# A change to a kernel

A Trainium2 kernel in Tile. Each change is traced through the code before it is run; then its result is given, and at the end why.

## The inputs

From the reference program:

~~~python
D_MODEL = 1024
BATCH = 1
SEQ = 512
DEPTH = 2
GRID_W = 64
CTX_LEN = 256
EPS = 1e-6
CONV_DIM = 512
CONV_WIDTH = 31
MLSTM_HEADS = 4
MLSTM_QK = 64
MLSTM_V = 128
MLSTM_CHUNK = 64
AB_SIZES = (CONV_DIM, CONV_DIM, MLSTM_HEADS * MLSTM_QK, MLSTM_HEADS * MLSTM_QK,
            MLSTM_HEADS * MLSTM_V, MLSTM_HEADS * MLSTM_V, 4 * MLSTM_HEADS)
AB_IN = sum(AB_SIZES)
AB_OUT = CONV_DIM + MLSTM_HEADS * MLSTM_V
MLA_HEADS = 16
MLA_Q_LORA = 512
MLA_KV_LORA = 256
MLA_NOPE = 64
MLA_ROPE = 32
MLA_V = 64
MLA_QK = MLA_NOPE + MLA_ROPE
MLA_IN = MLA_Q_LORA + MLA_KV_LORA + MLA_ROPE
ROPE_BASE = 10000.0
ATTN_BLOCK = 128
FFN_DIM = 2816
FFN_CONV_WIDTH = 3
DA_HEADS = 4
DA_HEAD_DIM = 64
DA_V_DIM = 2 * DA_HEAD_DIM
DA_QK = 2 * DA_HEADS * DA_HEAD_DIM
DA_WIDTH = DA_HEADS * DA_V_DIM
DIL_GROUPS = ((128, 1), (512, 4), (2048, 16))
DB_HEADS = 8
DB_HEAD_DIM = 64
DB_WIDTH = DB_HEADS * DB_HEAD_DIM
N_BRANCH = 2
FFN_HIDDEN = -(-8 * D_MODEL // (3 * 256)) * 256
Q_BLOCK = 128
def setup_inputs(seed=0):
    out = dict(first_inputs(seed))
    for name, value in second_inputs(seed + 1).items():
        if name != "x":
            out[name + "_2"] = value
    return out
def setup_inputs(seed=0):
    import zlib
    import numpy as np
    out = dict(_drawn_inputs(seed))
    spreads = {}
    factors = {'ab_ln_b': 4.162,
     'mla_q_norm': 8.0,
     'mla_q_gain': 8.0,
     'mla_k_gain': 8.0,
     'ffn_conv_b': 4.343}
    for name, (base, spread) in spreads.items():
        noise = np.random.default_rng([zlib.crc32(name.encode()), seed]).standard_normal(out[name].shape)
        drawn = base * np.exp(spread * noise) if base else spread * noise
        out[name] = jnp.asarray(drawn.astype(out[name].dtype))
    for name, factor in factors.items():
        out[name] = (out[name] * factor).astype(out[name].dtype)
    return out
~~~

## The kernel

This version passes the check below. Parts that the changes do not touch are left out, as marked.

~~~python
import math
from contextlib import ExitStack, contextmanager
from itertools import chain
import numpy as np
import concourse.bass as bass
import concourse.tile as tile
import concourse.bacc as bacc
from concourse import mybir
from concourse.bass_utils import run_bass_kernel_spmd
F32 = mybir.dt.float32
F32R = mybir.dt.float32r
AF = mybir.ActivationFunctionType
# ... lines 13 to 15 left out
P = 128
# ... lines 17 to 201 left out
class Prog:
    def __init__(self, tc, I, dbg=None):
        self.tc, self.nc, self.I = tc, tc.nc, I
        self.dbg = dbg
        self.pins = []
        self.pinned = False
        self.marks = []
        self.cnt = self.cols = self.owed = 0
# ... lines 210 to 215 left out
    def dump(self, name, aps):
        if self.dbg is None or name not in self.dbg:
            return
        for i, ap in enumerate(aps):
# ... lines 220 to 226 left out
    def ps(self, tag="mm"):
        self.cnt += 1
        return self.psp.tile([P, 512], F32, name=f"ps_{tag}_{self.cnt}", tag=tag)
# ... lines 230 to 234 left out
        self.nc.sync.dma_start(t[:, :n], src)
        return t
    def weights(self, src, n=WC, lo=None):
        r = self.raw(src, n)
        h = self.tl(self.wp, [P, WC], "whi", F32R)
        l = self.tl(self.wp, [P, WC], "wlo", F32R)
        self.nc.scalar.copy(h[:, :n], r[:, :n])
        (lo or self.nc.vector).tensor_tensor(l[:, :n], r[:, :n], h[:, :n].bitcast(F32), ALU.subtract)
        return h, l
    def split(self, *a, **k):
        self.split_g(*a, **k)()
    def split_g(self, hi, lo, src, scale=None, bias=None):
        nc = self.nc
        if bias is not None:
            nc.scalar.activation(hi, src, AF.Identity, bias=bias)
            return lambda: nc.vector.scalar_tensor_tensor(lo, src, bias, hi.bitcast(F32), ALU.add, ALU.subtract)
        if scale is not None:
            nc.scalar.activation(hi, src, AF.Copy, scale=scale)
            return lambda: nc.vector.scalar_tensor_tensor(lo, src, scale, hi.bitcast(F32), ALU.mult, ALU.subtract)
        nc.scalar.copy(hi, src)
        return lambda: nc.vector.tensor_tensor(lo, src, hi.bitcast(F32), ALU.subtract)
    def pin(self, ins):
        if self.pinned:
            self.tc.keep_in_program_order(ins)
        return ins
    def by_parts(self, parts, units, cost, make, factor, loop):
        left, each = iter(()), 0
        self.pinned = True
        for a, b in parts:
            t, at = 0, self.LOOP
            for u in units:
                t += cost(a, b) / 2400
                while at + each / 2 < t + 0.4 and next(left, 0) != 0:
                    at += each
                make(u, a, b)
                at = max(at, t + 0.4) + each / 3
            next(left, None)
            R = factor(a, b)
            for _ in left:
                pass
            left, each = loop(R, a, b), (b - a) * 1.13 / 256
        for _ in left:
            pass
        self.pinned = False
    LOOP = 4.0
    def mm3(self, out, a, b, first, last):
        mm = self.nc.tensor.matmul
        mm(out, a[0], b[0], start=first, stop=False)
        mm(out, a[0], b[1], start=False, stop=False)
        mm(out, a[1], b[0], start=False, stop=last)
    def pe(self, ins):
        self.last_pe = ins
        return ins
    def mark(self):
        self.marks.append(self.last_pe)
        self.pins = [(0, self.marks[-self.LAG])] if len(self.marks) >= self.LAG else []
        self.run_t = 0
    LAG = 6
    def mm(self, out, w, x, **k):
        self.cols += x.shape[-1]
        if self.pins:
            self.run_t += x.shape[-1]
            if len(self.pins) > 1 and self.run_t >= self.pins[1][0]:
                self.pins.pop(0)
            t, ins = self.pins[0]
            if t + 12000 < self.run_t and not self.marks:
                self.pins = []
            elif t <= self.run_t:
                with self.tc.issue_after(ins.ins):
                    return self.nc.tensor.matmul(out, w, x, **k)
        return self.nc.tensor.matmul(out, w, x, **k)
    def fm_g(self, wts, rhs, segs, m=P, tag="mm", every=0):
        mm = self.mm
        outs = [self.ps(tag) for _ in segs]
        n = len(wts)
        for k, (wh, wl, c) in enumerate(wts):
            xh, xl = rhs[k]
            for (w, x, f, s) in (
                (wh, xh, k == 0, False), (wh, xl, False, False), (wl, xh, False, k == n - 1)
            ):
                for o, (lo, hi) in zip(outs, segs):
                    mm(o[:m, : hi - lo], w[:, c : c + m], x[:, lo:hi], start=f, stop=s)
            if every and (k + 1) % every == 0 and k + 1 < n:
                yield
        return outs
    def fmk_g(self, src, rhs, segs, tag="mm", every=0):
        wh, wl = self.weights(src)
        return (yield from self.fm_g([(wh, wl, P * k) for k in range(KD)], rhs, segs, P, tag, every))
    @staticmethod
    def whole(g):
        while True:
            try:
                next(g)
            except StopIteration as e:
                return e.value
    def fm(self, *a, **k):
        return self.whole(self.fm_g(*a, **k))
    def fmk(self, *a, **k):
        return self.whole(self.fmk_g(*a, **k))
    def tm(self, lhss, wts, n, tags=("mm",) * 2 + ("ml",) * 3 + ("st",)):
        mm = self.mm
        outs = [self.ps(t) for _, t in zip(lhss, tags)]
        for k, (wh, wl, c) in enumerate(wts):
            ws = slice(c, c + n)
            for o, lhs in zip(outs, lhss):
                ah, al = lhs[k]
                mm(o[:, :n], ah, wh[:, ws], start=(k == 0), stop=False)
                mm(o[:, :n], ah, wl[:, ws], start=False, stop=False)
                mm(o[:, :n], al, wh[:, ws], start=False, stop=(k == len(wts) - 1))
        return outs
    def rstd(self, blocks, dim, eps, name, more=None):
        nc = self.nc
        n = len(blocks)
        st = self.ps("st")
        for i, b in enumerate(blocks):
# ... lines 350 to 365 left out
    def over(self, cols, out, mat="I"):
        for i, c in enumerate(cols):
# ... lines 368 to 385 left out
    def factor(self, S, a, b):
        cols = [(i * P, i * P + P) for i in range((b - a) // P)]
        r = self.rstd([S[0][:, a + i : a + j] for i, j in cols], D, EPS, "x2", [S[1][:, i:j] for i, j in cols])
        one = self.last_mm
        R = self.ps("st")
        self.over([r[:, i : i + 1] for i in range(len(cols))], R)
        self.pins, self.run_t = [(self.PIN[0], one), (self.PIN[1], self.last_mm)], 0
# ... lines 393 to 407 left out
        ps = self.ps("ad")
# ... lines 409 to 429 left out
        ps = self.ps("ad")
# ... lines 431 to 456 left out
    def fill(self, us):
        self.owed += 2400 * us
        while self.owed > 0:
            if not self.step():
                self.owed = 0
    WAIT = 1
    def step(self):
        c = self.cols
        if next(self.side_work, 0) in (0, self.WAIT):
            return False
        self.owed -= self.cols - c
# ... lines 468 to 473 left out
    def first(self):
# ... lines 475 to 477 left out
        with tc.tile_pool(name="n0", bufs=2) as tp, tc.tile_pool(name="raw0", bufs=self.RAW0) as rp:
# ... lines 479 to 489 left out
            R = [self.ps("st") for _ in range(2)]
# ... lines 491 to 518 left out
        return hs, [[lat[i], c] for i, c in enumerate((ctx[0][:, :TC], ctx[1][:, :TC], ctx[0][:, TC:]))]
# ... lines 520 to 566 left out
    def mixer0(self, hs, made):
        nc, tc, I = self.nc, self.tc, self.I
        SEG = self.SEG
        with tc.tile_pool(name="m0a", bufs=1) as mp, tc.tile_pool(name="m0t", bufs=2) as tp:
            def pair():
# ... lines 572 to 583 left out
            def work():
# ... lines 585 to 587 left out
                for j in range(4):
                    if j == self.NORM:
                        yield from self.conv_norm(mp, accs, mixc)
                    t = pair()
# ... lines 592 to 600 left out
            for i in range(4):
                t = pair()
# ... lines 603 to 613 left out
            for tb, o in enumerate(os):
# ... lines 615 to 662 left out
    def conv_g(self, mp, j, hs, cw, made=None):
# ... lines 664 to 684 left out
        for c, w in enumerate(order):
# ... lines 686 to 703 left out
    def conv_norm(self, mp, accs, mix):
# ... lines 705 to 713 left out
        def both(cols):
            l, c = self.ps("st"), self.ps("st")
            self.over([cols[:, 2 + i : 3 + i] for i in range(4)], l)
            self.over([cols[:, i : i + 1] for i in range(2)], c)
            return l, c
        st = self.ps("st")
        for i, o in enumerate(offs):
# ... lines 721 to 757 left out
    def gates0(self, mp, tp, G16):
        nc = self.nc
        pt = self.ps("st")
        for tb in range(6):
            nc.tensor.transpose(pt[:, 16 * tb : 16 * tb + 16], G16[:, tb * P : tb * P + P], self.con("I")[:16, :16])
        gt = mp.tile([P, 6, 2, 2, 4], F32, name="gt")
        nc.scalar.copy(gt.rearrange("p t d x h -> p (t d x h)"), pt[:, :96])
# ... lines 765 to 788 left out
                o = self.ps("st")
# ... lines 790 to 806 left out
        for xi, src in enumerate((LI, LF, F_)):
            o = self.ps("st")
# ... lines 809 to 811 left out
        o = self.ps("st")
# ... lines 813 to 828 left out
    def mlstm(self, tp, q, k_, v1, gate, th):
# ... lines 830 to 834 left out
                l, c = self.ps("st"), self.ps("st")
# ... lines 836 to 845 left out
        for h in range(4):
# ... lines 847 to 850 left out
            for ib in range(6):
# ... lines 852 to 893 left out
                for d, (s, js) in enumerate(S):
# ... lines 895 to 908 left out
            def end(h=h, hs=hs, ss=ss):
                rs = self.rstd_of(ss, 6, 128, EPS, "l6")
                nc.vector.tensor_tensor(hs, hs, rs.unsqueeze(2).to_broadcast([P, 6, P]), ALU.mult)
                while len(th) <= h:
                    self.more(1)
                for (a, b), t in zip(self.SEG, th[h]):
                    pt = self.ps("st")
                    for i in range((b - a) // P):
                        nc.tensor.transpose(pt[:, i * P : i * P + P], hs[:, a // P + i, :], self.con("I"))
                    nc.vector.scalar_tensor_tensor(t, t, 1.0, pt[:, : b - a], ALU.add, ALU.mult)
        end()
    def conv_ffn(self, layer, hs, ctx, begin, sq, loop=None):
# ... lines 921 to 925 left out
        with tc.tile_pool(name=f"f{layer}", bufs=1) as fp:
# ... lines 927 to 933 left out
            for pi, kt in enumerate(PARTS):
# ... lines 935 to 992 left out
    def ffn_down(self, layer, hid, w, m2, segs, lo, after=None):
# ... lines 994 to 1008 left out
    def mixer1a(self, mp, hs):
        nc, tc, I = self.nc, self.tc, self.I
        SEG = self.SEG
        if True:
# ... lines 1013 to 1016 left out
            with tc.tile_pool(name="m1t", bufs=2) as tp, self.psums(5, 3):
                acc = self.tl(tp, [P, TA], "sqa")
                for k, os in enumerate(self.staged([I["m_ckv"][k] for k in range(2)], hs, True)):
# ... lines 1020 to 1029 left out
                pt = self.ps("st")
                for tb in range(6):
                    nc.tensor.transpose(pt[:, 32 * tb : 32 * tb + 32], kr[:, tb * P : tb * P + P], self.con("I")[:32, :32])
                k0 = self.tl(tp, [P, 6, 32], "k0")
                nc.scalar.copy(k0.rearrange("p t c -> p (t c)"), pt[:, :192])
# ... lines 1035 to 1038 left out
                for n in ("q", "k"):
                    tb_ = mp.tile([P, 4, 4, 16], F32, name=f"rt_{n}")
                    g = self.par(f"{n}_rope")
                    for i, (cs, lo) in enumerate((("mcos", 0), ("msin", 16), ("msin", 0), ("mcos", 16))):
# ... lines 1043 to 1053 left out
                    nc.vector.tensor_tensor(KR[:, 2:6, o : o + 16], KR[:, 2:6, o : o + 16], t1, op)
                acc = self.tl(tp, [P, TA], "sqa")
                for k in range(4):
                    (o,) = self.fmk(I["m_cq"][k], hs, SEG[:1])
                    self.split(cq[k][0], cq[k][1], o, scale=self.par("q_norm", k, k + 1))
                    if k == 0:
                        nc.scalar.activation(acc[:, :T], o, AF.Square)
                    else:
                        s = self.tl(tp, [P, TA], "sqt")
                        nc.scalar.activation(s[:, :T], o, AF.Square)
                        nc.gpsimd.tensor_tensor(acc[:, :T], acc[:, :T], s[:, :T], ALU.add)
                rq = self.rstd([acc[:, i * P : i * P + P] for i in range(4)], 512, EPS, "rq")
            self.lat = (cq, ckv, KR, krs, rc, rq, tabs)
    def mixer1b(self, m1, h2):
        nc, tc, I = self.nc, self.tc, self.I
        cq, ckv, KR, krs, rc, rq, tabs = self.lat
        if True:
            with tc.tile_pool(name="m1b", bufs=2) as tp, self.psums(2, 2, 2):
                new = [([], [], [], []) for _ in range(4)]
                turned = [([], []) for _ in range(4)]
                heads = [[] for _ in range(4)]
                nxt = []
                def make(qd):
                    q = self.mla_q(tp, qd, cq, rq, tabs["q"], *new[qd][2:])
                    kv = self.mla_kv(tp, qd, ckv, rc, KR, krs, *new[qd][:2])
                    if qd:
                        yield from q
                        yield from kv
                    else:
                        for n in (2, 1, 1, 1, 1):
                            for _ in range(n):
                                next(kv)
                            next(q, None)
                        nxt.append(make(1))
                        for _ in range(self.EARLY):
                            next(nxt[0])
                    yield from turn(qd, 0)
                def turn(qd, i):
                    return self.mla_turn(tp, new[qd][0], new[qd][2], 2 * i, turned[qd][i])
                def out(qd):
                    for mg in range(2):
                        w = self.weights(I["m_o"][mg * 4 + qd])
                        for di in range(4):
                            d = 4 * mg + di
                            (o,) = self.fm([(w[0], w[1], 512 * k + P * di) for k in range(2)], heads[qd], [(0, T)])
                            xs = self.xs(d, TC, TA)
                            nc.vector.scalar_tensor_tensor(xs, o, self.m(1, 2, d, 0), xs, ALU.mult, ALU.add)
                            yield
                def work():
                    for qd in range(4):
                        while self.at < qd:
                            yield self.WAIT
                        yield from turn(qd, 1)
                        if qd < 3:
                            yield from make(qd + 1) if qd else nxt[0]
                        if qd:
                            yield from out(qd - 1)
                def units():
                    for qd in range(4):
                        self.at = qd
                        for i in range(2):
                            self.until(lambda: len(turned[qd][i]) == 2)
                            if (qd, i) == (3, 0):
                                m1.close()
                                self.hp = h2.enter_context(tc.tile_pool(name="h2", bufs=16, side="right"))
# ... lines 1119 to 1125 stand in the diff
                    pass
                self.side_work = work()
                self.owed = 0
                self.attend(units())
                while self.step():
                    pass
                ohl = heads[3]
                ws = [self.weights(I["m_o"][mg * 4 + 3]) for mg in range(2)]
                st = self.turn(
                    1, 3, self.h_tiles(T), self.tl(tp, [P, TA], "p", bufs=4)[:, :T],
                    lambda: self.tl(tp, [P, 6, 256], "pT", bufs=3)[:, 0],
                )
                def unit(d, a, b):
                    w = ws[d // 4]
                    (o,) = self.fm([(w[0], w[1], 512 * k + P * (d % 4)) for k in range(2)], ohl, [(a - TC, b - TC)])
                    xs = self.xs(d, a, b)
                    self.pin(nc.vector.scalar_tensor_tensor(xs, o[:, : b - a], self.m(1, 2, d, 0), xs, ALU.mult, ALU.add))
                    self.turn_sq(st, d, a, b)
                self.by_parts(
                    [(TC + a, TC + b) for a, b in self.HALF], range(KD), lambda a, b: 6 * (b - a), unit,
                    lambda a, b: self.turn_factor(st, a, b), lambda R, a, b: self.turn_loop(st, R, a, b),
                )
                return st[2]
    EARLY = 3
    def mla_kv(self, tp, qd, ckv, rc, KR, krs, Ks, Vs):
        nc = self.nc
        w = self.weights(self.I["m_ukv"][qd])
        for tb in range(6):
            sl = slice(tb * P, tb * P + P)
            (o,) = self.tm([[(c[0][:, sl], c[1][:, sl]) for c in ckv]], [(w[0], w[1], 512 * k) for k in range(2)], 512)
            v = self.tl(tp, [P, 256], "V", bufs=12)
            nc.scalar.activation(v, o[:, 256:512], AF.Copy, scale=rc[:, tb : tb + 1])
            k = self.tl(tp, [P, 4, 96], "K", bufs=11)
            nc.vector.tensor_scalar_mul(
                k[:, :, 0:64], o[:, 0:256].rearrange("p (h c) -> p h c", h=4), rc[:, tb : tb + 1]
            )
            sq = self.tl(tp, [P, 4, 96], "qsq")
            nc.scalar.activation(sq[:, :, 0:64], k[:, :, 0:64], AF.Square)
            ss = self.small([P, 4], "kss")
            nc.vector.tensor_reduce(ss, sq[:, :, 0:64], AX.X, ALU.add)
            nc.vector.tensor_scalar(ss, ss, krs[:, tb : tb + 1], 1.0, ALU.add, ALU.mult)
            rk = self.rstd_of(ss, 4, 96, EPS, "k4")
            nc.gpsimd.tensor_tensor(k[:, :, 0:64], k[:, :, 0:64], rk.unsqueeze(2).to_broadcast([P, 4, 64]), ALU.mult)
            nc.gpsimd.tensor_tensor(
                k[:, :, 64:96], KR[:, tb].unsqueeze(1).to_broadcast([P, 4, 32]),
                rk.unsqueeze(2).to_broadcast([P, 4, 32]), ALU.mult,
            )
            Ks.append(k)
            Vs.append(v)
            yield
    def mla_q(self, tp, qd, cq, rq, tab, Qs, scs):
        nc = self.nc
        ws = [self.weights(self.I["m_uq"][qd * 2 + i], 768) for i in range(2)]
        for tb in range(4):
            sl = slice(tb * P, tb * P + P)
            (o,) = self.tm(
                [[(c[0][:, sl], c[1][:, sl]) for c in cq]],
                [(ws[k // 2][0], ws[k // 2][1], 384 * (k % 2)) for k in range(4)], 384,
            )
            q = self.tl(tp, [P, 4, 96], "Q", bufs=8)
            nc.scalar.activation(q.rearrange("p h c -> p (h c)"), o[:, :384], AF.Copy, scale=rq[:, tb : tb + 1])
            sq = self.tl(tp, [P, 4, 96], "qsq")
            nc.scalar.activation(sq, q, AF.Square)
            ss = self.small([P, 4], "kss")
            nc.vector.tensor_reduce(ss, sq, AX.X, ALU.add)
            r = self.rstd_of(ss, 4, 96, EPS, "k4")
            sc = self.tl(self.sm, [P, 2, 4], "qsc", bufs=8)
            nc.vector.tensor_scalar_mul(sc[:, 0], r, 96.0 ** -0.5)
            nc.vector.tensor_scalar_mul(sc[:, 1], r, -(96.0 ** -0.5))
            t = self.tl(tp, [P, 4, 4, 16], "rot", bufs=1)
            r1, r2 = q[:, :, 64:80], q[:, :, 80:96]
            for i, src in enumerate((r1, r2, r1, r2)):
                nc.gpsimd.tensor_tensor(t[:, i], src, tab[:, i, tb].unsqueeze(1).to_broadcast([P, 4, 16]), ALU.mult)
            nc.vector.tensor_tensor(r1, t[:, 0], t[:, 1], ALU.subtract)
            nc.vector.tensor_tensor(r2, t[:, 2], t[:, 3], ALU.add)
            Qs.append(q)
            scs.append(sc)
            yield
    def mla_turn(self, tp, K, Q, h0, out):
        nc = self.nc
        ident = self.con("I")
        for h in (h0, h0 + 1):
            kt = self.tl(tp, [96, TA], "kT", bufs=4)
            for a, n in ((0, 4), (4, 2)):
                pt = self.ps("st")
                for i in range(n):
                    nc.tensor.transpose(pt[:96, i * P : i * P + P], K[a + i][:, h, :], ident)
                dst, src = kt[:, a * P : (a + n) * P], pt[:96, : n * P]
                if a == 0:
                    nc.scalar.activation(dst, src, AF.Copy, scale=self.par("k_gain", rows=96))
                else:
                    nc.vector.tensor_scalar_mul(dst, src, self.par("k_gain", rows=96))
            qt = self.tl(tp, [96, T], "qT", bufs=4)
            pt = self.ps("st")
            for i in range(4):
                nc.tensor.transpose(pt[:96, i * P : i * P + P], Q[i][:, h, :], ident)
            nc.scalar.activation(qt, pt[:96], AF.Copy, scale=self.par("q_gain", rows=96))
# ... lines 1223 to 1228 stand in the diff
        ident = self.con("I")
        kT, qT = turned
        h = 2 * pair + i
        qb = 2 * g + qi
        s = self.psp.two()
        for c in range(2):
            pe(nc.tensor.matmul(
                s[:, c, :384], qT[:, qb * P : qb * P + P], kT[:, c * 384 : c * 384 + 384], start=True, stop=True
            ))
        mx = self.small([P, 1], "mx")
        nc.vector.tensor_reduce(mx, s[:, :, :384], AX.XY, ALU.max)
        nb = self.small([P, 1], "nb")
        nc.vector.tensor_tensor(nb, mx, qs[qb][:, 1, h : h + 1], ALU.mult)
        p = self.tl(tp, [P, TA], "p", bufs=4)
        sm = self.small([P, 1], "sm")
        nc.scalar.activation(
            p.rearrange("p (c n) -> p c n", c=2), s[:, :, :384], AF.Exp, bias=nb, scale=qs[qb][:, 0, h : h + 1],
            accum_out=sm,
        )
        rs = self.small([P, 1], "rsm")
        nc.vector.reciprocal(rs, sm)
        nc.vector.tensor_scalar_mul(p, p, rs)
        yield
        if qi == 0:
            if i == 0:
# ... lines 1254 to 1261 stand in the diff
            src = pt[:, : n * P].rearrange("p (k q) -> p k q", k=n)
            if (a == 0) == (qi == 0):
                nc.vector.tensor_copy(dst, src)
            else:
                nc.scalar.copy(dst, src)
        yield
        if (i, qi) != (1, 1):
            return
        if g == 0:
            out.append([self.tl(tp, [P, T], "mo", F32R, bufs=8) for _ in range(2)])
        o = self.ps()[:, :256]
        for kb in range(6):
            for c in range(2):
                pe(nc.tensor.matmul(
                    o[64 * c : 64 * c + 64], V[kb][:, 128 * pair + 64 * c : 128 * pair + 64 * c + 64],
                    pTs[c][:, kb, :], start=(kb == 0), stop=(kb == 5),
                ))
        qs_ = slice(g * 256, g * 256 + 256)
        self.split(out[pair][0][:, qs_], out[pair][1][:, qs_], o)
    HALF = ((0, 256), (256, 512))
    def pre(self, g, tile2, sq):
        xg = [[self.tl(self.xgp, [P, TX], "xg", F32R) for _ in range(2)] for _ in range(KD)]
        return g, xg, tile2, sq
    def pre_x(self, st, k, a, b):
        self.pre_part(st, k, a - TC, b - TC)
    def pre_part(self, st, k, a, b):
        low = self.pre_g(st, k, a, b)
        self.pin(low())
    def pre_g(self, st, k, a, b):
        nc = self.nc
        g, xg, acc, sq = st
        x = self.xl[k][:, a:b]
        low = self.split_g(xg[k][0][:, a:b], xg[k][1][:, a:b], x, scale=self.par(g, k, k + 1))
        if k == 0:
            nc.scalar.activation(acc[:, a:b], x, AF.Square)
        else:
            s = sq()
            nc.scalar.activation(s[:, : b - a], x, AF.Square)
            self.pin(nc.gpsimd.tensor_tensor(acc[:, a:b], acc[:, a:b], s[:, : b - a], ALU.add))
        return low
    def post_loop(self, ys, R, g, a, b, after):
        nc = self.nc
        low = None
        after_last = int(g == "ffn_post1")
        for k in range(KD):
            y, x = ys[k][:, a:b], self.xl[k][:, a:b]
            self.pin(nc.vector.scalar_tensor_tensor(y, y, self.par(g, k, k + 1), R[:, : b - a], ALU.mult, ALU.mult))
            self.pin((nc.gpsimd if k in self.XP[after_last] else nc.vector).tensor_tensor(x, x, y, ALU.add))
            before, low = low, after(k, a, b)
            if before:
                self.pin(before())
            yield
        if low:
            self.pin(low())
    XP = ((), (0, 2, 4, 6))
    def make_R(self, acc):
        r = self.rstd([acc[:, i * P : i * P + P] for i in range(4)], D, EPS, "x4")
        Rp = self.ps("st")
        self.over([r[:, i : i + 1] for i in range(4)], Rp)
        R = self.tl(self.xgp, [P, T], "R", bufs=1)
        self.nc.scalar.copy(R, Rp)
        return R
    def rope(self, ap, ps):
        nc = self.nc
        out = self.tl(ap, [P, T], "qk", bufs=self.QK)
        nc.scalar.copy(out, ps)
        sw = self.tl(ap, [P, T], "rsw", bufs=3)
        for a in (0, 64):
            nc.scalar.dma_start(sw[a : a + 32], out[a + 32 : a + 64])
            nc.scalar.dma_start(sw[a + 32 : a + 64], out[a : a + 32])
        nc.vector.tensor_tensor(out, out, self.CR, ALU.mult)
        nc.gpsimd.tensor_tensor(sw, sw, self.SR, ALU.mult)
        nc.vector.tensor_tensor(out, out, sw, ALU.add)
        return out
    QK = 11
    def mixer2(self, l, xg, acc, after):
# ... lines 1338 to 1347 left out
        with tc.tile_pool(name=f"ma{l}", bufs=2) as ap:
# ... lines 1349 to 1376 left out
                return gt
            def gates(d):
                for i in range(2):
                    yield from project(I[f"d_gt{l}"][2 * d + i], gts[d], gate)
            def stack(h):
                self.until(lambda: len(dq[h]) == 2)
                return self.stack(ap, four(h % 2, F32R), *dq[h])
            srcs = [I[f"d_qk{l}"][i] for i in range(8)]
            qk = {}
            for i, (o,) in enumerate(self.staged(srcs[:3], xg)):
                dq[i // 2].append(rope(o))
            def work():
                yield from project(srcs[3], dq[1], rope)
                yield from self.values(ap, l, 0, xg, nat, r, 0, va)
                for i in range(4, 8):
                    yield from project(srcs[i], dq[i // 2], rope)
                yield from self.values(ap, l, 1, xg, win, r, 8, vw)
                yield from self.values(ap, l, 2, xg, cls, r, 4, v1)
                for i in range(24):
                    if i == 8:
                        yield from self.values(ap, l, 3, xg, cls, r, 4, v2)
                    yield from project(I[f"l_qk{l}"][i], lq[i // 6], rope)
                for d in range(3):
                    yield from gates(d)
            def units():
                for h in range(4):
                    for qb in range(4):
                        if (h, qb) == (3, 3):
                            self.until(lambda: len(lq[0]) == 6)
                        yield 1, self.FILL[0], self.diff_unit(ap, h, qb, qk[h], va, lam, of[h], sub)
                        if (h, qb) == (0, 1):
                            qk[1] = stack(1)
                        if qb == 3 and h < 2:
                            qk[h + 2] = stack(h + 2)
                        elif qb == 3:
                            t = four(h % 2)
                            if h == 2:
                                nc.sync.dma_start(t, I["dmask"])
                                qk["dm"] = t
                            else:
                                of.extend(t[:, i] for i in range(4))
                for hp in range(4):
                    pT = []
                    for u in range(8):
                        if u == self.READY:
                            self.until(lambda: hp == 3 or len(lq[hp + 1]) == 6)
                        yield 2, self.FILL[1 + (hp > 0)], self.dil_unit(
                            ap, hp, u // 4, u % 4, lq[hp], (vw, v1, v2), qk["dm"], of[4 + hp], pT
                        )
            self.side_work = work()
            self.owed = 0
            self.fill(self.FILL[3][0])
            qk[0] = stack(0)
            self.fill(self.FILL[3][1])
            self.attend(units())
            self.side(999)
            mg = self.merge(ap, l, gates, gts, of)
            ys = [self.tl(ap, [P, T], "v", bufs=12) for _ in range(KD)]
            S = [self.tl(ap, [P, T], "rsw", bufs=3), None]
            def made(o, d, a, b):
                self.add_sq(S, d, o, a, lambda: self.tl(ap, [P, T], "p", bufs=4))
                nc.scalar.copy(ys[d][:, a:b], o)
            for d in range(5):
                (o,) = self.fmk(I[f"d_wo{l}"][d], mg, [(0, T)])
                made(o, d, 0, T)
            ws = [self.weights(I[f"d_wo{l}"][d]) for d in range(5, KD)]
            st = self.pre(
                f"ffn_pre{l}", self.tl(ap, [P, T], "rsw", bufs=3), lambda: self.tl(ap, [P, T], "p", bufs=4)
            )
            def unit(d, a, b):
                w = ws[d - 5]
                (o,) = self.fm([(w[0], w[1], P * k) for k in range(KD)], mg, [(a, b)])
                made(o[:, : b - a], d, a, b)
            self.by_parts(
                self.HALF, range(5, KD), lambda a, b: 24 * (b - a), unit, lambda a, b: self.factor(S, a, b),
                lambda R, a, b: self.post_loop(ys, R, f"mix_post{l}", a, b, lambda *q: self.pre_g(st, *q)),
            )
            return after(*st[1:3])
    def until(self, cond):
        while not cond():
            self.step()
    def merge(self, ap, l, gates, gts, of):
        nc, I = self.nc, self.I
        o2 = []
        for k in range(8):
            tags = ("v", 12) if k < 6 else ("qk", self.QK)
            hl = [self.tl(ap, [P, T], tags[0], F32R, bufs=tags[1]) for _ in range(2)]
            self.split(hl[0], hl[1], of[k])
            o2.append(hl)
        lows = [self.tl(ap, [P, 4, T], "pT", F32R) for _ in range(2)]
        rest = self.tl(ap, [P, 4, T], "of", F32R, bufs=1)
        mg = []
        for d in range(KD):
            wh, wl = self.weights(I[f"d_wab{l}"][d])
            g = gts[d]
            for i in range(2):
                (q,) = self.fm([(wh, wl, P * k) for k in range(4 * i, 4 * i + 4)], o2[4 * i : 4 * i + 4], [(0, T)])
                nc.vector.scalar_tensor_tensor(g[i], g[i], 1.0, q, ALU.add, ALU.mult)
            nc.gpsimd.tensor_tensor(g[0], g[0], g[1], ALU.add)
            hl = [self.tl(ap, [P, T], "od", F32R, bufs=4) if d < 4 else rest[:, d - 4], lows[d // 4][:, d % 4]]
            self.split(hl[0], hl[1], g[0], scale=0.5)
            mg.append(hl)
            if d + 3 < KD:
                self.whole(gates(d + 3))
        return mg
    def lam(self, ap, l):
        nc = self.nc
        p = self.tl(ap, [P, 2, 2, 64], "p", bufs=4)
        nc.sync.dma_start(p.rearrange("p a b c -> p (a b c)"), self.I["lam"][l])
# ... lines 1486 to 1488 left out
        nc.vector.tensor_reduce(s, t, AX.X, ALU.add)
        nc.scalar.activation(s, s, AF.Exp)
        out = self.small([P, 1], "lam")
        init = 0.8 - 0.6 * math.exp(-0.3 * l)
        nc.vector.tensor_tensor(out, s[:, 1:2], s[:, 0:1], ALU.subtract)
        nc.vector.tensor_scalar_add(out, out, -init)
        return out
    def values(self, ap, l, vi, xg, blocks, r, r0, out):
        nc = self.nc
        mm = self.mm
        outs = [self.ps() for _ in blocks]
        for c in range(4):
            wh, wl = self.weights(self.I[f"d_v{l}"][4 * vi + c])
            for kk in range(2):
                k = 2 * c + kk
                ws = slice(512 * kk, 512 * kk + 512)
                for o, block in zip(outs, blocks):
                    xh, xl = block(xg[k][0]), block(xg[k][1])
                    mm(o, xh, wh[:, ws], start=(k == 0), stop=False)
                    mm(o, xh, wl[:, ws], start=False, stop=False)
                    mm(o, xl, wh[:, ws], start=False, stop=(k == KD - 1))
                if k < KD - 1:
                    yield
        for i, o in enumerate(outs):
            v = self.tl(ap, [P, T], "v", bufs=12)
            if i % 2:
                nc.scalar.activation(v, o, AF.Copy, scale=r[:, r0 + i : r0 + i + 1])
            else:
                nc.vector.tensor_scalar_mul(v, o, r[:, r0 + i : r0 + i + 1])
            out.append(v)
        yield
    def stack(self, ap, t, q, k):
        nc = self.nc
        halves = (slice(0, 64), slice(64, 128))
        def swapped(src):
            sw = self.tl(ap, [P, T], "rsw", bufs=3)
            for c, r in enumerate(halves):
                self.SWQ(sw[halves[1 - c]], src[r])
            return sw
        qt, kt = t[:, :2], t[:, 2:]
        kl = self.tl(ap, [P, T], "qk", F32R, bufs=self.QK)
        for src, to in ((k, kt), (q, qt)):
            sw = swapped(src)
            for c, r in enumerate(halves):
                nc.scalar.copy(to[r, c], src[r])
                o = halves[1 - c]
                if src is k:
                    nc.gpsimd.tensor_copy(to[o, c], sw[o])
                    nc.vector.tensor_tensor(kl[r], k[r], to[r, c].bitcast(F32), ALU.subtract)
                else:
                    nc.scalar.copy(to[o, c], sw[o])
                    nc.vector.tensor_tensor(to[o, c], sw[o], to[o, c].bitcast(F32), ALU.subtract)
        return qt, kt, kl
    FILL = ((1.2, 3.7, 1.2, 1.2), (3.5, 2.2, 1.2), (2, 1.2, 0.7), (4, 12))
    READY = 5
    def attend(self, units):
        now, late = [], None
        def stage(u):
            next(u, 0)
            self.mark()
        def retire(fill):
            nonlocal late
            u = now.pop(0)
            stage(u)
            self.fill(fill[1])
            stage(u)
            if late:
                stage(late)
            late = u
            self.fill(fill[2])
        for ahead, fill, u in units:
            stage(u)
            if len(fill) > 3:
                self.fill(fill[3])
                stage(u)
            now.append(u)
            self.fill(fill[0])
            if len(now) > ahead:
                retire(fill)
        while now:
            retire(fill)
        next(late, 0)
        self.marks, self.pins = [], []
    def diff_unit(self, ap, h, qb, qk, va, lam, of, sub):
        nc, pe = self.nc, self.pe
        mm, ident = nc.tensor.matmul, self.con("I")
        q, k, kl = qk
        sl = slice(qb * P, qb * P + P)
        sm = self.small([P, 2], "dsm")
        ps_, s_ = [], []
        for c in range(2):
            s = self.ps("st")
            s_.append(s)
            r = slice(64 * c, 64 * c + 64)
            pe(mm(s, q[:, c, sl], k[:, c], start=True, stop=False))
            pe(mm(s, q[r, c, sl], kl[r], start=False, stop=True))
            mx = self.small([P, 1], "mx")
            nc.vector.tensor_reduce(mx, s, AX.X, ALU.max)
            nc.vector.tensor_scalar_mul(mx, mx, -0.125)
            p = self.tl(ap, [P, T], "p", bufs=4)
            nc.scalar.activation(p, s, AF.Exp, bias=mx, scale=0.125, accum_out=sm[:, c : c + 1])
            ps_.append(p)
            if c == 0:
                yield
        rs = self.small([P, 2], "drs")
        nc.vector.reciprocal(rs, sm)
        nc.vector.tensor_tensor(rs[:, 1:2], rs[:, 1:2], lam, ALU.mult)
        nc.vector.tensor_scalar_mul(ps_[1], ps_[1], rs[:, 1:2])
        nc.vector.scalar_tensor_tensor(ps_[0], ps_[0], rs[:, 0:1], ps_[1], ALU.mult, ALU.add)
        yield
        if qb == 0:
            self.aT = self.tl(ap, [P, 4, 4, P], "pT")
            self.ss = self.small([P, 4], "dss")
        aT, ss = self.aT, self.ss
        for kb in range(4):
            pe(nc.tensor.transpose(s_[0][:, kb * P : kb * P + P], ps_[0][:, kb * P : kb * P + P], ident))
        nc.scalar.copy(aT[:, qb].rearrange("p k q -> p (k q)"), s_[0])
        yield
        self.until(lambda: len(va) == 4)
        o = s_[1][:, :P]
        for kb in range(4):
            pe(mm(o, aT[:, qb, kb], va[kb][:, h * P : h * P + P], start=(kb == 0), stop=(kb == 3)))
        nc.scalar.copy(of[:, sl], o)
        nc.scalar.activation(ps_[0][:, :P], o, AF.Square, accum_out=ss[:, qb : qb + 1])
        self.spare = s_[0]
        if qb < 3:
            return
        r = self.rstd_of(ss, 4, P, 1e-5, "d4")
# ... lines 1617 to 1619 left out
        pt = self.spare if h < 3 else self.ps("st")
        for i in range(4):
            pe(nc.tensor.transpose(pt[:, i * P : i * P + P], ov[:, i], ident))
        nc.scalar.activation(of, pt, AF.Copy, scale=sub)
    def dil_unit(self, ap, hp, c, b, t, vs, dm, of, pTs):
# ... lines 1625 to 1628 left out
        s = self.ps("st")
# ... lines 1630 to 1657 left out
        o = self.ps("st")
# ... lines 1659 to 1662 left out
        for w in range(4):
            for half in range(2):
                for c, h in enumerate(hs):
# ... lines 1666 to 1669 left out
        for b in range(4):
            for g in (1, 2):
                for c, h in enumerate(hs):
# ... lines 1673 to 1677 left out
    def ffn2(self, l, xg, acc, nxt, after):
        nc, tc, I = self.nc, self.tc, self.I
        R = self.make_R(acc)
        with tc.tile_pool(name=f"sf{l}", bufs=1) as fp, tc.tile_pool(name=f"st{l}", bufs=2) as tp:
# ... lines 1682 to 1717 left out
            for pi, kt in enumerate(PARTS):
# ... lines 1719 to 1737 left out
    def psums(self, mm, st, two=0, **more):
        return Psums(self, dict(mm=mm, st=st, two=two, **more))
    def run(self, out, stop=None):
# ... lines 1741 to 1743 left out
        with (
            tc.tile_pool(name="cons", bufs=1) as cp,
            tc.tile_pool(name="small", bufs=4) as self.sm,
            tc.tile_pool(name="w", bufs=3) as self.wp,
        ):
# ... lines 1749 to 1760 left out
            with tc.tile_pool(name="xl", bufs=8) as self.xlp, ExitStack() as late:
                if not self.block1():
                    return
                self.xgp = late.enter_context(tc.tile_pool(name="xg", bufs=16))
# ... lines 1765 to 1789 left out
    def block1(self):
# ... lines 1791 to 1793 left out
        with (
            tc.tile_pool(name="xc", bufs=8) as self.xcp, tc.tile_pool(name="ad", bufs=1) as self.adp,
            tc.tile_pool(name="h1", bufs=16) as self.hp,
# ... lines 1797 to 1828 left out
        self.before = getattr(self.prog, "psp", None)
# ... lines 1830 to 1850 left out
~~~

## The check

Each version is built for the chip and then run in the instruction-level simulator with its race detector on. The run must end, and the outputs must be finite and agree with the reference within bounds. A version can fail by a data race, a semaphore race, a deadlock, NaN or inf, wrong values, a read of memory that it has not written, or a refusal by the build. The simulator fills memory that was never written with NaN and refuses most reads of bytes that still belong to an earlier tile. Tile gives a tile its slot at its first write; tiles of one tag take their slots in the order in which the code first writes them, while other ready work may be reordered; a deadlock over slots is found when the kernel is built.

## Change 1, to the kernel above

~~~diff
--- before.py
+++ after.py
@@ -1119,7 +1119,7 @@
                             for g in range(2):
                                 for h in range(2):
                                     for qi in range(2):
-                                        yield 1, self.FILLM[qd], self.mla_unit(
+                                        yield self.AHEAD, self.FILLM[qd], self.mla_unit(
                                             tp, new[qd][1], new[qd][3], i, g, h, qi, turned[qd][i][h], heads[qd]
                                         )
                 for _ in make(0):
@@ -1223,6 +1223,7 @@
             out.append((kt, qt))
             self.cols += 20 * P
             yield
+    AHEAD = 2
     FILLM = ((0.8, 0.7, 0.5),) * 4
     def mla_unit(self, tp, V, qs, pair, g, i, qi, turned, out):
         nc, pe = self.nc, self.pe
@@ -1254,8 +1255,8 @@
                 self.pTs = []
             self.pTs.append(self.tl(tp, [P, 6, 256], "pT", bufs=3))
         pTs = self.pTs
-        for b, (a, n) in enumerate(((0, 4), (4, 2))):
-            pt = s[:, b]
+        for a, n in ((0, 4), (4, 2)):
+            pt = self.ps("st")
             for j in range(n):
                 pe(nc.tensor.transpose(pt[:, j * P : j * P + P], p[:, (a + j) * P : (a + j + 1) * P], ident))
             dst = pTs[i][:, a : a + n, qi * P : qi * P + P]
~~~

### Trace

1. The diff, hunk by hunk:
 - `units()` yields `self.AHEAD` in place of 1, so the lag between a unit's first stage and its later stages grows.
 - `AHEAD = 2` is a new class attribute.
 - `pt = self.ps("st")` replaces `s[:, b]`: two one-bank tiles of tag "st" per unit. `enumerate` goes; the tag "two" loses its transposes.

2. PSUM: `self.psums(2, 2, 2)` gives mm 2 banks, st 2 and two double-bank tiles 4, so 8 of 8. Could three units in flight need three "two" tiles? The last access to `s` is now the Exp inside stage 1, before the first `yield`. The third unit's scores therefore wait only for the first unit's Exp and max, which do not depend on the third unit. Closed.

3. New "st" tiles: unit transposes write `pt[:, :n*P]`, at most 512 fp32, which is one bank. The copy reads exactly `pt[:, : n * P]`, written by the n transposes. `mla_turn` rotates through the same two slots, and each of its tiles is written and evacuated before its yield. VectorE and ScalarE may read PSUM. Closed; no cycle.

4. SBUF rotation: tag "p" has 4 slots. With AHEAD 2, units u, u+1 and u+2 hold a `p` when u is retired: three slots. "mx", "nb", "sm" and "rsm" are used only in stage 1. `self.pTs` is reset and appended to in stage 2, and stages 2 run in unit order; stage 3 of a unit follows its own stage 2 in the same `retire`. Closed.

5. The side work is emitted between stages. Does anything there assume how far the units have come? `out(qd)` reads `heads[qd]` over `[(0, T)]`. Those tiles are filled in stage 3 of units with (i, qi) = (1, 1): `qs_ = slice(g * 256, g * 256 + 256)`. The only guard on `out(qd - 1)` is `while self.at < qd`, and `self.at = qd` is set when `attend` asks for the next unit. At that moment `now` holds AHEAD unretired units. Before the change it held one; now it holds two: a = (pair 1, g 1, h 1, qi 0) and b = (1, 1, 1, 1) of the previous quad. Stage 3 of b writes columns 256..511 of `heads[qd-1][1]`.

6. Quads 1 and 2: `make(qd + 1)` stands before `out(qd - 1)`. It costs 4 × 4608 columns for q alone (4 weights × 3 × 384), far more than the fills until b retires. The V and K reuse also lies behind those q steps, so b's late V read precedes it. Closed for these two.

7. Quad 3: `if qd < 3` skips make, so `out(2)` directly follows `turn(3, 1)`, two steps of `20 * P` = 2560 columns. Is the side work already waiting when `at` becomes 3? During quad 2 it owes 5120 (turn) + 18432 (q) + 6 × 3072 = 18432 (kv) + 5120 (turn) + 8 × 3072 = 24576 (out(1)) = 71680. Sixteen units give 16 × 2.0 × 2400 = 76800. It reaches WAIT, and `fill` sets `owed = 0`.

8. By hand from `at = 3`, AHEAD 2:
 - Unit A stage 1; fill 0.8: owed 1920, one turn step, -640.
 - Retire a: stage 2; fill 0.7: 1040, second turn step, -1520. Stage 3 of a returns at `(i, qi) != (1, 1)`. Fill 0.5: -320, no step.
 - Unit B stage 1; fill 0.8: 1600, so a step runs: turn ends, `out(2)` loads weights and calls `self.fm(..., heads[2], [(0, T)])`.
 - Only afterwards does retire b reach stages 2 and 3. A fill of 0.7 in between makes owed -1472 + 1680 = 208, so a second `out(2)` step precedes stage 3 too.

 With AHEAD 1, b was retired in the first iteration: 1920 - 2560 + 1680 = 1040, the second turn step, then stage 3, before any `out(2)`. That agrees with the passing version.

9. What does that matmul read? `heads[2][1]` exists, because its g = 0 stage 3 appended it and wrote columns 0..255. Columns 256..511 have no earlier writer under that tile. Tag "mo" has 8 slots and four tiles per quad, so the slots last belonged to `heads[0][1]`. Tile orders by traced accesses, so b's later split becomes a write after this read; it cannot supply the data. The read hits bytes still owned by an earlier tile.

10. Weighing: slots and banks close, and no wait cycle appears. The fault in steps 8 and 9 is fixed by emission order, so it occurs on every schedule. Wrong values would follow if the read were allowed, but the simulator should refuse it first. Forecast: the run stops at `out(2)`'s first group with a read of the unwritten half of `heads[2][1]`.

Verdict before the run: it reads memory that it has not written, or goes out of bounds (chance of passing: 4 in 100).

### Result

The version read memory that it had not written, or went out of bounds.

~~~text
RuntimeError: Attempt to read data for sbuf tensor mo_2238_11963 (id: 1641) accessed memory that's potentially conflicting with
  - mo_1718_10232 (line 232, 
~~~

## Trying a fix

Steps 8 and 9 found it: `out(2)` is emitted before stage 3 of unit b. The message's mo_2238_11963 fits `heads[2][1]`, with columns 256..511 unwritten; mo_1718_10232 is an earlier "mo" tile in that slot, likely `heads[0][1]`. The message is cut after line 232. The guard must count finished quads.

~~~diff
--- before.py
+++ after.py
@@ -1108,4 +1108,6 @@
                             yield from make(qd + 1) if qd else nxt[0]
                         if qd:
+                            while self.mla_done < qd:
+                                yield self.WAIT
                             yield from out(qd - 1)
                 def units():
@@ -1127,4 +1129,5 @@
                 self.side_work = work()
                 self.owed = 0
+                self.mla_done = 0
                 self.attend(units())
                 while self.step():
@@ -1280,4 +1283,5 @@
         qs_ = slice(g * 256, g * 256 + 256)
         self.split(out[pair][0][:, qs_], out[pair][1][:, qs_], o)
+        self.mla_done += pair * g
     HALF = ((0, 256), (256, 512))
     def pre(self, g, tile2, sq):
~~~

`mla_done` grows only after the split with pair 1 and g 1, a quad's last write to its heads, so `out(qd - 1)` always reads full tiles. The new wait could spin `until`, but `turned[qd][1]` and `turned[qd + 1][0]` are made before it. Tiles and banks are unchanged. What remains is a fault hidden by the first, in the reuse of "kT", "V" or "st" slots; the columns counted leave room, so a pass is likely. Chance of passing: 88 in 100.

The patched version passed the check.

The run confirms that `out(2)` no longer reads unfinished heads. The patch cures the fault and keeps `AHEAD = 2` and the "st" tiles; the patched version was not run on a chip. The two `out(2)` steps that were emitted before unit b's `split` now come after it. The reuse of "V" and "kT" slots still rests on column counts, not on a guard; this check found no fault there. That `heads[0][1]` held the bytes stays a reading.

## Why change 1 failed

The deciding rule is Tile's: a read emitted before the write cannot get its data, because Tile orders accesses as they are traced. `while self.at < qd` counts quads started, not heads finished. Before the change, only the lag of one unit, together with the two steps of `turn(3, 1)`, protected the read in quad 3. A chip would multiply the stale bytes of the slot and give wrong values (not run).

The trace in hindsight. Steps 7 to 9 decided it and hold: the side work's 71680 columns against 76800 of fill, then 1920 - 2560 + 1680 - 2560 + 1200 + 1920 = 1600 owed when `out(2)` first runs, and the rotation over eight slots. The AHEAD 1 count of 1040 agrees too.

Step 2 takes the bank layout from `self.psums(2, 2, 2)`, whose class body is left out. Step 7 assumes that no backlog is carried into quad 2; the printed totals support this.

The message comes from a read during simulation, so the build had finished without a slot deadlock. The patched version also ran to the end with `AHEAD = 2` and the "st" tiles, so what steps 2 to 4 closed met no fault in the check.

To carry over. When a software pipeline's lag grows, check each consumer guarded by a counter of work started, such as `self.at`, by counting the emitted steps between that counter's rise and the last unit's final write. Take the iteration with the least work in between, here the last quad, where `make` is skipped.
